# A change to a kernel

A Trainium2 kernel in raw Bass. Each change is traced through the code before it is run; then its result is given, and at the end why.

## The inputs

From the reference program:

~~~python
D_MODEL = 1024
BATCH = 1
SEQ = 256
DEPTH = 4
CHUNK = 64
N_MIXERS = 3
EPS = 1e-6
D_FF = 4 * D_MODEL
MEM_LEN = 256
X_HEADS = 4
X_HEAD_DIM = 256
X_WIDTH = X_HEADS * X_HEAD_DIM
SSM_D_INNER = 2 * D_MODEL
SSM_HEAD_DIM = 64
SSM_HEADS = SSM_D_INNER // SSM_HEAD_DIM
SSM_GROUPS = 8
SSM_HPG = SSM_HEADS // SSM_GROUPS
SSM_STATE = 128
SSM_CONV = 4
SSM_BC = SSM_GROUPS * SSM_STATE
SSM_CONV_DIM = SSM_D_INNER + 2 * SSM_BC
SSM_IN = SSM_D_INNER + SSM_CONV_DIM + SSM_HEADS + X_WIDTH
DIFF_HEADS = 8
DIFF_HEAD_DIM = 64
DIFF_V_DIM = 2 * DIFF_HEAD_DIM
DIFF_QK = DIFF_HEADS * 2 * DIFF_HEAD_DIM
DIFF_WIDTH = DIFF_HEADS * DIFF_V_DIM
DIFF_IN = 2 * DIFF_QK + DIFF_WIDTH + X_WIDTH
Q_BLOCK = 128
SGU_BLOCK = 128
SGU_GROUPS = 8
SGU_WIDTH = D_MODEL
SGU_GROUP_DIM = SGU_WIDTH // SGU_GROUPS
SGU_IN = 2 * SGU_WIDTH + X_WIDTH
N_SSM = (DEPTH + 2) // 3
N_DIFF = (DEPTH + 1) // 3
N_SGU = DEPTH // 3
kernel_name = 'hybrid_streaming_encoder_trunk'
~~~

The reference program's inputs, by name, type and shape:

~~~text
x: float32 [1, 256, 1024]
mem: float32 [1, 256, 1024]
norm_mix: float32 [4, 1024]
norm_ffn: float32 [4, 1024]
mem_norm: float32 [1024]
w_mem_kv: float32 [4, 1024, 2048]
xq_norm: float32 [4, 256]
xk_norm: float32 [4, 256]
w_ff1: float32 [4, 1024, 4096]
w_ff2: float32 [4, 4096, 1024]
w_in_ssm: float32 [2, 1024, 7200]
ssm_conv_w: float32 [2, 4, 4096]
ssm_conv_b: float32 [2, 4096]
ssm_dt_bias: float32 [2, 32]
ssm_a_log: float32 [2, 32]
ssm_d: float32 [2, 32]
ssm_gate_norm: float32 [2, 2048]
w_out_ssm: float32 [2, 3072, 1024]
w_in_diff: float32 [1, 1024, 4096]
diff_q_norm: float32 [1, 64]
diff_k_norm: float32 [1, 64]
diff_lq1: float32 [1, 64]
diff_lk1: float32 [1, 64]
diff_lq2: float32 [1, 64]
diff_lk2: float32 [1, 64]
diff_sub_norm: float32 [1, 128]
w_out_diff: float32 [1, 2048, 1024]
w_in_sgu: float32 [1, 1024, 3072]
sgu_v_norm: float32 [1, 1024]
sgu_w_s: float32 [1, 8, 128, 128]
sgu_b_s: float32 [1, 8, 128]
w_out_sgu: float32 [1, 2048, 1024]
~~~

## The kernel

This version passes the check below. Parts that the changes do not touch are left out, as marked.

~~~python
import math
from contextlib import ExitStack
import numpy as np
import concourse.bass as bass
from concourse import mybir
F32 = mybir.dt.float32
F32R = mybir.dt.float32r
I32 = mybir.dt.int32
ALU = mybir.AluOpType
ACT = mybir.ActivationFunctionType
AX = mybir.AxisListType
P = 128
D, SEQ, DEPTH, DFF = 1024, 256, 4, 4096
MEM = 256
TT = SEQ // P
XH, XD = 4, 256
DIN, SH, SG, SHD, SN, TAPS = 2048, 32, 8, 64, 128, 4
HPG = SH // SG
# ... lines 19 to 27 left out
RING = 4
AHEAD = 4
KIND = [i % 3 for i in range(DEPTH)]
# ... lines 31 to 40 left out
    _n += _w
NPC = _n
RW = {"dt_bias": 0, "a_log": 64, "ssm_d": 128, "lq1": 192, "lk1": 256, "lq2": 320, "lk2": 384}
NRW = 448
CN = {"ident": 0, "upto": 128, "after": 256, "dist": 384, "sgu_mask": 384 + 384}
NCN = CN["sgu_mask"] + 128
# ... lines 47 to 53 stand in the diff
    "x_add": (0, 1.5, 0), "sgu_sq": (1.2, 0, 0), "sgu_red": (0, 1.2, 0), "sgu_scale": (0, 1.0, 0), "sgu_mix": (0, 1.0, 0.86), "sgu_mask": (0, 1.2, 0),
}
LATE = 2.0
class Job:
    def __init__(self, plan, banks, act, dve):
        self.banks, self.readers = banks, (act, dve)
        self.done = self.act = self.dve = 0
        self.before = []
        for b in banks:
            old = plan.last.get(b)
            if old is not None and old not in self.before:
                assert old.is_read(), (b, len(plan.steps))
                self.before.append(old)
            plan.last[b] = self
    def is_read(self):
        return self.done and (self.act or not self.readers[0]) and (self.dve or not self.readers[1])
    def finish(self, plan):
        plan.n_jobs += 1
        self.done = plan.n_jobs
# ... lines 73 to 80 left out
class Plan:
    def __init__(self):
        self.steps, self.units, self.release = [], [], []
# ... lines 84 to 95 left out
    def step(self, kind, **kw):
        kw["kind"] = kind
        kw.setdefault("w", len(self.units))
        kw["low_later"] = self.low_later
        self.steps.append(kw)
        self.n[kind, "placed"] = self.n.get((kind, "placed"), 0) + 1
        a, d, p = COST.get(kind, (0, 0, 0))
        self.work(a, d, p)
        return kw
# ... lines 105 to 112 left out
        banks = (2 * self.pair, 2 * self.pair + 1)
        self.until(lambda: all(b not in self.last or self.last[b].is_read() for b in banks))
        return Job(self, banks, act, dve)
    def misc_job(self, act, dve, read=True):
        for _ in range(len(self.misc)):
            self.misc_at += 1
            bank = self.misc[self.misc_at % len(self.misc)]
            if bank not in self.last or self.last[bank].is_read():
                break
        job = Job(self, (bank,), act, dve)
        job.finish(self)
        if read:
            job.read_act(self)
            job.read_dve(self)
        return job
    def spawn(self, thread, delay=0):
        entry = [delay, thread, len(self.units), None]
        self.threads.append(entry)
        if delay == 0:
            self.advance(entry)
        return entry
# ... lines 134 to 161 left out
    def unit(self, form, src, weight, job, first, last, part, at=None, nf=0, then=None):
# ... lines 163 to 189 left out
        job = self.misc_job(True, True)
# ... lines 191 to 202 left out
        while self.turning in self.threads:
# ... lines 204 to 229 left out
        job = self.stream_job(True, True)
        self.block("nat", src, weight, col, job, lambda: self.row_norm(job, groups, r, dst, 4 * n, gain))
    def plain(self, form, src, weight, col, evac, **kw):
        job = self.stream_job(True, False)
# ... lines 234 to 254 left out
        job = self.misc_job(True, True, read=False)
# ... lines 256 to 271 left out
        job = self.misc_job(True, True)
# ... lines 273 to 280 left out
    def build(self):
        self.turning, self.ready, self.ready_at, self.v_act, self.x_halves = None, {}, {}, {}, (0, 0)
# ... lines 283 to 311 left out
        for i in range(DEPTH):
            kind, l = KIND[i], count[KIND[i]]
# ... lines 314 to 437 left out
    def ssm(self, i, l):
# ... lines 439 to 449 left out
        job = self.misc_job(False, True, read=False)
        job.done = 0
        self.n_jobs -= 1
        self.unit("dt", "hT", ("dt", l, 0), job, True, True, self.parts["hT"][3], then=lambda: self.spawn(self.dt_chain(i, l, job)))
        conv, xs_act, z_act = {}, {}, {}
        self.decay_act = None
        self.norm_ahead = True
        def silu(job, ft):
            yield 1, "conv"
            job.read_act(self)
            job.read_dve(self)
            self.step("conv", l=l, ft=ft, half=1, job=job)
            yield 2, "silu"
            conv[ft] = self.count("silu")
            self.step("silu", ft=ft, dve=job.dve)
            if ft < 16:
                yield 2 if ft == 4 else 1, "xs_turn"
                jobs = [self.misc_job(True, False) for _ in range(TT)]
                self.step("xs_turn", k=ft // 4, conv=conv[ft], jobs=jobs)
                xs_act[ft // 4] = jobs[-1].act
        def conv_block(ft):
            job = self.stream_job(True, True)
            def taps():
                if 0 < ft < 16:
                    self.until(lambda: ft // 4 - 1 in xs_act)
# ... lines 475 to 513 stand in the diff
                    yield 1
                self.step("ssd_o", g=g, n=n, h_act=jobs["H"].act, z_act=z_act[g // 2], job=self.misc_job(False, True))
                self.spawn(square(g), 1)
        def square(g):
            n = l * SG + g
            self.step("yg_square", g=g, n=n)
            if g in (3, 5, 7):
                self.spawn(group_norm({3: (0, 1, 2, 3), 5: (4, 5), 7: (6, 7)}[g]), 1)
            yield 1
        def group_norm(gs):
            n = self.count("gn")
            self.step("group_r", what=SSM, n=n, first=gs[0] * TT, count=len(gs) * TT, squares=("yg_sq", l * SG + gs[-1] + 1))
# ... lines 526 to 531 left out
        for what, k in (("bc", 16), ("bc", 24), ("xs", 0), ("z", 0), ("xs", 1), ("bc", 20), ("z", 1), ("bc", 28), ("q", 0), ("xs", 2), ("z", 2),
# ... lines 533 to 565 left out
        job = self.misc_job(True, False)
        self.step("decay", n=l + 1, job=job)
        self.decay_act = job.act
    def diff(self, i, l):
        w = ("w_in_diff", l)
        r = ("x", self.r_x)
        dv_act, o_act = {}, {}
# ... lines 573 to 599 left out
        def heads():
            for h in range(DH):
                while not self.turned(("dq", h // 4), ("dk", h // 4)) or h // 4 not in dv_act:
                    yield 1
                self.spawn(one(h))
                yield 4
# ... lines 606 to 683 left out
def bass_trunk(nc, A, out):
    plan = Plan()
    steps, NU = plan.steps, len(plan.units)
    ctx = ExitStack()
    with ctx:
        at = [-(-nc.sbuf_base // 64) * 64]
        def sb(name, shape, dt=F32, offset=None):
            size = -(-int(np.prod(shape[1:])) * (2 if dt == mybir.dt.bfloat16 else 4) // 32) * 32
            if offset is None:
                offset = at[0]
                at[0] += size
            return nc.alloc_sbuf_tensor_at(name, shape, dt, offset=offset)
# ... lines 696 to 701 left out
        o_act = here()
# ... lines 703 to 721 left out
        o_s2 = here()
# ... lines 723 to 730 left out
        assert here() <= nc.sbuf_usable_end, here() - nc.sbuf_usable_end
        bcT = sb("bcT", [P, 16, SEQ], F32, o_act)
        xs = sb("xs", [P, TT, DIN], F32, o_act + 24 * SEQ * 4)
        dqT = sb("dqT", [P, 8, SEQ], F32, o_act)
        dkT = sb("dkT", [P, 8, SEQ], F32, o_act + 8 * SEQ * 4)
        dv = sb("dv", [P, TT, D], F32, o_act + 24 * SEQ * 4)
# ... lines 737 to 744 stand in the diff
        rf = [sb("rf0", [P, 4 * SEQ], F32, o_s1), sb("rf1", [P, 4 * SEQ], F32, o_s2)]
# ... lines 746 to 754 stand in the diff
            assert cur[0] <= 272
            return st[:, cur[0] - n:cur[0]]
        ss_mem, ss_x, ss, ss_f = stat(4), stat(4), stat(2), stat(2)
        r_m, r_x, r_ff, r_m2, r_x2 = stat(2), stat(2), stat(2), stat(2), stat(2)
        ta, tb = stat(16), stat(16)
        ssn, r_nt = stat(16), stat(16)
# ... lines 761 to 764 left out
        expa, decay = stat(32), stat(64)
        dts = [xdt[:, 0, k // 4, 64 * (k % 4):64 * (k % 4) + 64] for k in range(8)]
        dt_keep = sb("dt_keep", [P, 128])
        dt_v, adt = dt_keep[:, 0:64], dt_keep[:, 64:128]
        dtT = sb("dtT", [P, SEQ], F32, o_s1)
        assert here() <= nc.sbuf_usable_end, here() - nc.sbuf_usable_end
        ps = ctx.enter_context(nc.psum_tensor("ps", [P, 8, 512], F32))
        def sem(name):
            return ctx.enter_context(nc.semaphore(name))
        raw_in = [sem(f"raw_in{s}") for s in range(RING)]
        w_hi, w_used = sem("w_hi"), sem("w_used")
        w_lo = [sem("w_lo_pool"), sem("w_lo_dve")]
# ... lines 777 to 782 stand in the diff
        act_chain, dve_chain = sem("act_chain"), sem("dve_chain")
        setup_done, expa_done = sem("setup_done"), sem("expa_done")
        sumsq, r_new, r_ffn_new, xn_new = sem("sumsq"), sem("r_new"), sem("r_ffn_new"), sem("xn_new")
# ... lines 786 to 792 stand in the diff
        sg_in, sg_w, sg_sq, sg_red, sg_v = sem("sg_in"), sem("sg_w"), sem("sg_sq"), sem("sg_red"), sem("sg_v")
        ready_sems = {"mem_in0": mem_in[0], "mem_in1": mem_in[1], "mem_in2": mem_in[2], "mem_in3": mem_in[3], "xn_new": xn_new, "mix_new": mix_new, "dve_free": dve_free}
        ident = consts[:, CN["ident"]:CN["ident"] + P]
        upto = consts[:, CN["upto"]:CN["upto"] + P]
        after = consts[:, CN["after"]:CN["after"] + P]
# ... lines 798 to 803 left out
        mem_cols = slice(PC["mem_norm"], PC["mem_norm"] + 8)
# ... lines 805 to 824 left out
        def _(sp):
# ... lines 826 to 828 left out
            def mem_part(m):
                c = slice(m * 2 * P, (m + 1) * 2 * P)
                sp.dma_start(mix[:, :, D + c.start:D + c.stop], m_in[:, :, c]).then_inc(mem_in[m], 16)
            def weights(u):
                sp.dma_start(raw[:, u % RING, :], A["wstream"][u]).then_inc(raw_in[u % RING], 16)
            g = mem_cols
            mem_part(0)
            sp.dma_start(raw[:, 0, 0:COLS], A["wstream"][0][:, 0:COLS]).then_inc(w0_in, 16)
            mem_part(1)
            sp.dma_start(raw[:, 0, COLS:UNIT], A["wstream"][0][:, COLS:UNIT]).then_inc(raw_in[0], 16)
# ... lines 839 to 842 left out
            weights(3)
            sp.dma_start(x[:, :, :], x_rows).then_inc(x_in, 16)
            sp.wait_ge(w_lo[plan.lo_on[0]], plan.lo_n[0])
            weights(RING)
            sp.dma_start(pc[:, 0:g.start], A["percol"][:, 0:g.start]).then_inc(pc_in, 16)
# ... lines 848 to 854 stand in the diff
            sp.wait_ge(dve_free, plan.x_halves[0])
            sp.dma_start(x_out[:, :, 0:half], x[:, :, 0:half]).then_inc(stored, 16)
            for t in range(TT):
                sp.wait_ge(tail_added, t + 1)
                sp.dma_start(x_out[:, t, half:D], x[:, t, half:D]).then_inc(stored, 16)
            sp.wait_ge(stored, 48)
        @block.gpsimd
        def _(pool):
            links = [0]
            low = [0]
            def link(ins):
                links[0] += 1
                ins.then_inc(pool_chain, 1)
                pool.wait_ge(pool_chain, links[0])
# ... lines 869 to 883 left out
            def over(a, groups, width):
                return a.unsqueeze(2).to_broadcast([P, groups, width])
            def heads(a, n=HPG):
                return a.rearrange("p (h c) -> p h c", h=n)
# ... lines 888 to 900 left out
            for s in steps:
# ... lines 902 to 911 left out
                elif k == "norm_r":
# ... lines 913 to 917 left out
                    if s["r"]:
                        y2 = {"m": r_m2, "x": r_x2}[s["r"][0]]
                        total = heads(ssn[:, 0:n], TT)
                        link(pool.tensor_tensor(total, total, over(y2, TT, n // TT), ALU.mult))
                    rsqrt(r_nt[:, 0:n], ssn[:, 0:n], COLS // s["groups"]).then_inc(rn_new, 1)
                elif k == "dt_soft":
# ... lines 924 to 930 left out
                        link(pool.tensor_scalar(acc, acc, 1.0 / o, None, ALU.add))
                    link(pool.tensor_tensor(acc, acc, z, ALU.mult))
                    link(pool.tensor_scalar(acc, acc, 2.0, None, ALU.mult))
                    link(pool.tensor_tensor(dt_v, acc, big, ALU.add))
                    pool.wait_ge(expa_done, s["expa"])
# ... lines 936 to 960 stand in the diff
                    pool.wait_ge(act_free, s["xs"])
                    for b in range(TT):
                        a = dt_v[:, b * SH + HPG * g:b * SH + HPG * (g + 1)]
                        ins = pool.tensor_tensor(heads(xdt[:, g % 2, b, :]), heads(xs[:, b, g * GW:(g + 1) * GW]), over(a, HPG, SHD), ALU.mult)
                    d = rw[:, RW["ssm_d"] + SH * s["l"] + HPG * g:RW["ssm_d"] + SH * s["l"] + HPG * (g + 1)]
                    for b in range(TT):
                        c = xs[:, b, g * GW:(g + 1) * GW]
                        ins = pool.tensor_tensor(heads(c), heads(c), over(d, HPG, SHD), ALU.mult)
                    ins.then_inc(xdt_new, 1)
                elif k == "group_r":
                    pool.wait_ge({"yg_sq": yg_sq, "act_free": act_free, "sg_red": sg_red}[s["squares"][0]], s["squares"][1])
# ... lines 972 to 975 left out
        def _(pe):
            def banks_free(job):
                for b in job.before:
                    if b.act:
                        pe.wait_ge(act_free, b.act)
                    if b.dve:
                        pe.wait_ge(dve_free, b.dve)
            def split(job):
                pe.wait_ge(act_free, job.act)
                pe.wait_ge(dve_free, job.dve)
# ... lines 986 to 991 left out
            for s in steps:
# ... lines 993 to 1069 left out
                elif k == "turn":
                    banks_free(s["job"])
                    pe.wait_ge(ready_sems[s["ready"][0]], s["ready"][1])
# ... lines 1073 to 1080 left out
                elif k == "nt_turn":
                    banks_free(s["job"])
                    pe.wait_ge(dve_free, s["nt"])
                    m, b = s["m"], s["job"].banks[0]
                    for f in range(2):
                        for t in range(TT):
                            mm = pe.transpose(ps[:, b, f * SEQ + t * P:f * SEQ + (t + 1) * P], nt[:, t, (2 * m + f) * P:(2 * m + f + 1) * P], ident)
                    mm.then_inc(job_done, 1)
                elif k == "dt_turn":
                    banks_free(s["job"])
                    pe.wait_ge(dve_free, s["dtT"])
                    for t in range(TT):
                        mm = pe.transpose(ps[:, s["job"].banks[0], t * SH:(t + 1) * SH], dtT[0:SH, t * P:(t + 1) * P], ident[0:SH, 0:SH])
                    mm.then_inc(job_done, 1)
                elif k == "decay":
                    banks_free(s["job"])
                    pe.wait_ge(consts_in, 16)
# ... lines 1098 to 1104 stand in the diff
                        banks_free(job)
                        for f in range(4):
                            mm = pe.transpose(ps[:, job.banks[0], f * P:(f + 1) * P], xsT[:, f, t * P:(t + 1) * P], ident)
                        mm.then_inc(job_done, 1)
# ... lines 1109 to 1122 stand in the diff
                        tok = slice(t * P, (t + 1) * P)
                        mm = pe.matmul(ps[:, jobs["C"].banks[0], tok], bcT[:, g, tok], bcT[:, 8 + g, tok], start=True, stop=True, skip_group_check=True)
# ... lines 1125 to 1131 stand in the diff
                    pe.wait_ge(xw_new, n + 1)
                    pe.wait_ge(act_free, s["bn"])
                    pe.matmul(ps[:, jobs["H"].banks[0], 0:GW], Bn[:, :], xw[:, :], start=True, stop=True).then_inc(job_done, 1)
                    for b in range(TT):
                        job = jobs["Y", b]
                        banks_free(job)
                        pe.wait_ge(m_new, 2 * n + b + 1)
                        for h in range(HPG):
                            c0 = h * P - (h % 2) * SHD
                            mm = pe.matmul(ps[:, job.banks[0], c0:c0 + P], E[:, b, h * P:(h + 1) * P],
                                           xdt[:, g % 2, b, (h // 2) * P:(h // 2 + 1) * P], start=True, stop=True, skip_group_check=True)
                        mm.then_inc(job_done, 1)
                elif k == "ssd_o":
                    g, job = s["g"], s["job"]
                    banks_free(job)
# ... lines 1147 to 1214 left out
        def _(act):
            links = [0]
            cast = [0]
            def link(ins):
                links[0] += 1
                ins.then_inc(act_chain, 1)
                act.wait_ge(act_chain, links[0])
            def cast_to(n):
                while cast[0] < min(n, NU):
                    u = cast[0]
                    act.wait_ge(raw_in[u % RING], 16 * (u // RING + 1))
                    if u >= RING:
                        kind, value = plan.release[u - RING]
                        act.wait_ge(w_used if kind == "used" else job_done, value)
                        act.wait_ge(w_lo[plan.lo_on[u - RING]], plan.lo_n[u - RING])
                    if u == 0:
                        act.activation(w_hi_t[:, 0, COLS:UNIT], raw[:, 0, COLS:UNIT], ACT.Copy).then_inc(w_hi, 1)
                    else:
                        act.activation(w_hi_t[:, u % RING, :], raw[:, u % RING, :], ACT.Copy).then_inc(w_hi, 1)
# ... lines 1234 to 1241 left out
            act.activation(junk[:, 0:P], ident, ACT.Copy).then_inc(act_chain, 1)
# ... lines 1243 to 1245 left out
            act.activation(w_hi_t[:, 0, 0:COLS], raw[:, 0, 0:COLS], ACT.Copy).then_inc(w_half, 1)
            act.wait_ge(gain_in, 16)
            for s in steps:
# ... lines 1249 to 1252 left out
                elif k == "sgu_load":
                    act.wait_ge(ff_lo, s["nf"])
                    act.dma_start(wsT[:, :, :], A["sgu_wT"]).then_inc(sg_in, 16)
                    act.dma_start(sgain[:, :], A["sgu_gain"].partition_broadcast(P)).then_inc(sg_in, 16)
                elif k == "lam":
                    act.wait_ge(setup_done, 2)
                    act.activation(lam, lam, ACT.Exp).then_inc(expa_done, 1)
                elif k == "expa":
                    act.wait_ge(rows_in, 16)
                    act.activation(expa[:, :], rw[:, RW["a_log"] + SH * s["l"]:RW["a_log"] + SH * (s["l"] + 1)], ACT.Exp).then_inc(expa_done, 1)
                elif k == "ssq":
# ... lines 1264 to 1267 left out
                    else:
# ... lines 1269 to 1272 left out
                        if s["x_dve"]:
                            act.wait_ge(dve_free, s["x_dve"])
# ... lines 1275 to 1281 left out
                elif k == "turn":
                    job, hi, g = s["job"], T[s["dst"]][0], gains(s)
                    b = job.banks[0]
                    act.wait_ge(job_done, job.done)
# ... lines 1286 to 1291 left out
                elif k == "nt_turn":
                    dst = {"kT": kT, "qT": qT, "dq": dqT, "dk": dkT}[s["dst"]]
                    act.wait_ge(job_done, s["job"].done)
# ... lines 1295 to 1303 left out
                elif k == "norm_sq":
                    job = s["job"]
                    act.wait_ge(job_done, job.done)
# ... lines 1307 to 1315 left out
                elif k == "evac":
# ... lines 1317 to 1321 left out
                    act.wait_ge(job_done, job.done)
# ... lines 1323 to 1325 left out
                elif k == "conv":
                    job, h = s["job"], s["half"]
                    dst = xsT if s["ft"] < 16 else bcT[:, s["ft"] - 16:s["ft"] - 12, :]
                    act.wait_ge(job_done, job.done)
                    for f in (2 * h, 2 * h + 1):
                        c = s["l"] * TAPS * 32 + 3 * 32 + s["ft"] + f
                        ins = act.activation(dst[:, f, :], ps[:, job.banks[h], (f % 2) * SEQ:(f % 2 + 1) * SEQ], ACT.Identity,
                                             bias=col("conv_b", s["l"] * 32 + s["ft"] + f), scale=col("conv_w", c))
                    ins.then_inc(act_free if h else conv_in, 1)
                elif k == "silu":
                    dst = xsT[:, :, :] if s["ft"] < 16 else bcT[:, s["ft"] - 16:s["ft"] - 12, :]
                    act.wait_ge(dve_free, s["dve"])
                    act.activation(dst, dst, ACT.Silu).then_inc(conv_out, 1)
                elif k == "dt_turn":
                    act.wait_ge(dt_abs, s["n"])
# ... lines 1341 to 1359 stand in the diff
                    act.activation(hst[:, :], ps[:, job.banks[0], 0:GW], ACT.Copy).then_inc(act_free, 1)
                elif k == "yg_square":
                    act.wait_ge(yg_new, s["n"] + 1)
                    for t in range(TT):
                        ins = act.activation(junk[:, 0:GW], mix[:, t, s["g"] * GW:(s["g"] + 1) * GW], ACT.Square,
# ... lines 1365 to 1367 left out
                    ins.then_inc(yg_sq, 1)
                    act.wait_ge(yg_sq, s["n"] + 1)
                elif k == "group_scale":
                    act.wait_ge(gr_new, s["gn"])
                    for t in range(TT):
                        m = mix[:, t, s["g"] * GW:(s["g"] + 1) * GW]
                        ins = act.activation(m, m, ACT.Copy, scale=r_y[:, TT * s["g"] + t:TT * s["g"] + t + 1])
# ... lines 1375 to 1384 left out
                elif k == "d_turn":
                    act.wait_ge(job_done, s["job"].done)
                    act.activation(daT[:, :], ps[:, s["job"].banks[0], 0:384], ACT.Copy).then_inc(act_free, 1)
                elif k == "d_av":
                    h, job = s["h"], s["job"]
                    act.wait_ge(job_done, job.done)
# ... lines 1391 to 1406 left out
                elif k == "x_exp":
                    n = s["n"]
                    act.wait_ge(dve_free, s["job"].dve)
# ... lines 1410 to 1414 left out
                elif k == "x_turn":
                    act.wait_ge(job_done, s["job"].done)
                    act.activation(xpT[:, s["n"] % 2, :], ps[:, s["job"].banks[0], :], ACT.Copy).then_inc(act_free, 1)
                elif k == "x_out":
                    act.wait_ge(job_done, s["job"].done)
                    t0 = CROSS0 + 2 * s["h"]
                    act.activation(act_hi[:, t0:t0 + 2, :].rearrange("p a b -> p (a b)"), ps[:, s["job"].banks[0], :], ACT.Copy).then_inc(act_free, 1)
                elif k == "relu2":
                    job, r = s["job"], rf[s["nf"] % 2]
                    act.wait_ge(job_done, job.done)
# ... lines 1425 to 1431 left out
                elif k == "ff_split":
                    act.wait_ge(ff_r, s["nf"])
                    t0 = 4 * s["b"] % 24
                    act.activation(act_hi[:, t0:t0 + 4, :].rearrange("p a b -> p (a b)"), rf[s["nf"] % 2][:, :], ACT.Copy).then_inc(ff_hi, 1)
            cast_to(NU)
        @block.vector
        def _(dve):
            links = [0]
            def link(ins):
                links[0] += 1
                ins.then_inc(dve_chain, 1)
                dve.wait_ge(dve_chain, links[0])
            def over(a, groups, width):
                return a.unsqueeze(2).to_broadcast([P, groups, width])
            def heads(a, n=HPG):
                return a.rearrange("p (h c) -> p h c", h=n)
            low = [0]
            def lo_to(n):
                while low[0] < min(n, NU):
                    u = low[0]
                    if u == 0:
                        dve.wait_ge(w_hi, 1)
                        dve.tensor_tensor(w_lo_t[:, 0, COLS:UNIT], raw[:, 0, COLS:UNIT], w_hi_t[:, 0, COLS:UNIT].bitcast(F32), ALU.subtract).then_inc(w_lo[1], 1)
# ... lines 1455 to 1461 left out
            dve.tensor_tensor(w_lo_t[:, 0, 0:COLS], raw[:, 0, 0:COLS], w_hi_t[:, 0, 0:COLS].bitcast(F32), ALU.subtract).then_inc(w0_lo, 1)
            dve.wait_ge(gain_in, 16)
            for s in steps:
# ... lines 1465 to 1476 left out
                elif k == "lam_dot":
                    dve.wait_ge(rows_in, 16)
                    for m in range(2):
                        a, b = RW["lq%d" % (m + 1)], RW["lk%d" % (m + 1)]
                        link(dve.tensor_tensor(rw[:, a:a + 64], rw[:, a:a + 64], rw[:, b:b + 64], ALU.mult))
                        dve.tensor_reduce(lam[:, m:m + 1], rw[:, a:a + 64], AX.X, ALU.add).then_inc(setup_done, 1)
# ... lines 1483 to 1492 left out
                elif k == "turn":
# ... lines 1494 to 1508 left out
                    ins.then_inc(dve_free, 1)
# ... lines 1510 to 1513 left out
                elif k == "norm_mul":
# ... lines 1515 to 1526 left out
                    ins.then_inc(dve_free, 1)
                elif k == "conv":
# ... lines 1529 to 1541 left out
                    if h:
                        ins.then_inc(dve_free, 1)
                elif k == "dt":
                    dve.wait_ge(job_done, s["job"].done)
                    dve.tensor_copy(dtT[0:SH, :], ps[0:SH, s["job"].banks[0], 0:SEQ]).then_inc(dve_free, 1)
                elif k == "dt_turn":
                    dve.wait_ge(rows_in, 16)
                    dve.wait_ge(job_done, s["job"].done)
                    raw_dt, acc, big = dts[0], dts[5], dts[6]
                    bias = rw[:, RW["dt_bias"] + SH * s["l"]:RW["dt_bias"] + SH * (s["l"] + 1)].unsqueeze(1).to_broadcast([P, TT, SH])
                    dve.tensor_tensor(heads(acc, TT), heads(ps[:, s["job"].banks[0], 0:2 * SH], TT), bias, ALU.add).then_inc(dve_free, 1)
                    dve.wait_ge(dve_free, s["job"].dve)
                    link(dve.tensor_scalar(big, acc, 0.0, None, ALU.max))
                    dve.scalar_tensor_tensor(out=raw_dt, in0=acc, scalar=-1.0, in1=acc, op0=ALU.mult, op1=ALU.max).then_inc(dt_abs, 1)
                elif k == "dt_soft":
# ... lines 1557 to 1559 left out
                elif k == "ssd_a":
                    jc = s["jobs"]["C"]
                    dve.wait_ge(job_done, jc.done)
                    dve.tensor_tensor(cbm[:, :, :], ps[:, jc.banks[0], 0:2 * P].rearrange("p (t c) -> p t c", t=TT),
                                      upto.unsqueeze(1).to_broadcast([P, TT, P]), ALU.mult).then_inc(dve_free, 1)
                elif k == "ssd_m":
                    g = s["g"]
                    dve.wait_ge(act_free, s["decay"])
                    dve.wait_ge(xdt_new, s["n"] + 1)
# ... lines 1569 to 1577 stand in the diff
                    g, jobs = s["g"], s["jobs"]
                    for b in range(TT):
                        c = xs[:, b, g * GW:(g + 1) * GW]
                        job = jobs["Y", b]
                        dve.wait_ge(job_done, job.done)
                        y = ps[:, job.banks[0], :].rearrange("p (h c) -> p h c", h=HPG)[:, :, 0:SHD]
                        dve.tensor_tensor(heads(c), y, heads(c), ALU.add).then_inc(dve_free, 1)
                        dve.wait_ge(dve_free, job.dve)
                elif k == "ssd_o":
                    g, job = s["g"], s["job"]
                    dve.wait_ge(job_done, job.done)
                    dve.tensor_tensor(heads(yo[:, :]), heads(ps[:, job.banks[0], 0:GW]),
                                      over(decay[:, SH + HPG * g:SH + HPG * (g + 1)], HPG, SHD), ALU.mult).then_inc(dve_free, 1)
                    dve.wait_ge(dve_free, job.dve)
                    c = xs[:, 1, g * GW:(g + 1) * GW]
# ... lines 1593 to 1597 left out
                    ins.then_inc(yg_new, 1)
# ... lines 1599 to 1605 left out
                elif k == "d_score":
                    h = s["h"]
                    dve.wait_ge(consts_in, 16)
                    for m, job in enumerate(s["jobs"]):
                        dve.wait_ge(job_done, job.done)
                        ins = dve.scalar_tensor_tensor(out=dS[:, h % 2, m, :], in0=dist, scalar=2.0 ** -(h + 1), in1=ps[:, job.banks[0], 0:384],
                                                       op0=ALU.mult, op1=ALU.add)
                        ins.then_inc(dve_free, 1)
                        dve.wait_ge(dve_free, job.dve)
# ... lines 1615 to 1633 left out
                elif k == "sgu_mask":
                    dve.wait_ge(consts_in, 16)
                    dve.wait_ge(sg_in, 32)
                    dve.tensor_tensor(wsT[:, :, :], wsT[:, :, :], sgu_mask.unsqueeze(1).to_broadcast([P, SGG, P]), ALU.mult).then_inc(sg_w, 1)
                elif k == "sgu_red":
# ... lines 1639 to 1641 left out
                    dve.tensor_reduce(ssy[:, 8 * nb:8 * nb + 8], heads(sq, 8), AX.X, ALU.add).then_inc(sg_red, 1)
# ... lines 1643 to 1651 left out
                elif k == "sgu_mix":
                    t, half, job = s["t"], s["half"], s["job"]
                    dve.wait_ge(act_free, s["u_act"])
                    dve.wait_ge(job_done, job.done)
# ... lines 1656 to 1660 left out
                    ins.then_inc(dve_free, 1)
                elif k == "x_score":
                    n = s["n"]
                    dve.wait_ge(job_done, s["job"].done)
                    q = 2 * (n % 2)
                    dve.tensor_reduce(xnb[:, q:q + 2], ps[:, s["job"].banks[0], :].rearrange("p (t m) -> p t m", t=TT), AX.X, ALU.max,
                                      negate=True).then_inc(dve_free, 1)
# ... lines 1668 to 1678 left out
                elif k == "x_out":
                    dve.wait_ge(act_free, s["job"].act)
                    t0 = CROSS0 + 2 * s["h"]
                    dve.tensor_tensor(act_lo[:, t0:t0 + 2, :].rearrange("p a b -> p (a b)"), ps[:, s["job"].banks[0], :],
                                      act_hi[:, t0:t0 + 2, :].rearrange("p a b -> p (a b)").bitcast(F32), ALU.subtract).then_inc(dve_free, 1)
                elif k == "relu2":
# ... lines 1685 to 1691 left out
                    ins.then_inc(dve_free, 1)
                    dve.wait_ge(dve_free, job.dve)
                    dve.scalar_tensor_tensor(out=r[:, :], in0=r[:, :], scalar=0.0, in1=r[:, :], op0=ALU.max, op1=ALU.mult).then_inc(ff_r, 1)
                elif k == "ff_split":
                    dve.wait_ge(ff_hi, s["nf"])
                    t0 = 4 * s["b"] % 24
                    dve.tensor_tensor(act_lo[:, t0:t0 + 4, :].rearrange("p a b -> p (a b)"), rf[s["nf"] % 2][:, :],
                                      act_hi[:, t0:t0 + 4, :].rearrange("p a b -> p (a b)").bitcast(F32), ALU.subtract).then_inc(ff_lo, 1)
                elif k == "x_add":
# ... lines 1701 to 1704 left out
                    if not tail:
                        dve.wait_ge(job_done, job.done)
                    for t in range(TT):
                        if tail and t == 0:
                            dve.wait_ge(tail_done, 1)
                        elif tail:
                            dve.wait_ge(job_done, job.done)
# ... lines 1712 to 1718 left out
                    if not tail:
                        ins.then_inc(dve_free, 1)
# ... lines 1721 to 1736 left out
def kernel(**inputs):
# ... lines 1738 to 1752 left out
    rows = np.concatenate([a[n].reshape(-1) for n in ("ssm_dt_bias", "ssm_a_log", "ssm_d", "diff_lq1", "diff_lk1", "diff_lq2", "diff_lk2")])
# ... lines 1754 to 1764 left out
~~~

## The check

Each version is built for the chip and then run in the instruction-level simulator with its race detector on. The run must end, and the outputs must be finite and agree with the reference within bounds. A version can fail by a data race, a semaphore race, a deadlock, NaN or inf, wrong values, a read of memory that it has not written, or a refusal by the build. The simulator fills memory that was never written with NaN and refuses most reads of bytes that still belong to an earlier tile.

## Change 1, to the kernel above

~~~diff
--- before.py
+++ after.py
@@ -47,7 +47,7 @@
 COST = {
     "turn": (0.85, 0.9, 0.45), "nt_turn": (0.85, 0, 0.45), "norm_sq": (1.9, 0, 0), "norm_red": (0, 1.2, 0), "norm_r": (0, 0, 0), "norm_mul": (0, 1.45, 0),
     "evac": (1.2, 0, 0), "conv": (1.0, 2.7, 0), "silu": (1.1, 0, 0), "xs_turn": (1.2, 0, 0.9), "dt": (0, 0.4, 0), "dt_turn": (0.3, 0.7, 0.2),
-    "dt_soft": (0, 0.8, 0), "decay": (0.3, 0, 0.4), "ssd_mv": (0, 0, 0), "ssd_xd": (0, 0, 0), "ssd_a": (1.5, 0.6, 2.25), "ssd_m": (0, 1.8, 0), "ssd_b": (0.4, 0.85, 2.15),
+    "dt_soft": (0, 0.8, 0), "decay": (0.3, 0, 0.4), "ssd_mv": (0, 0, 0), "ssd_xd": (0, 0, 0), "ssd_a": (1.5, 0.6, 0.55), "ssd_m": (0, 1.8, 0), "ssd_b": (0.4, 0.85, 2.15),
     "ssd_o": (0, 1.7, 0.43), "yg_square": (1.2, 0, 0), "group_scale": (0.8, 0, 0), "d_score": (0, 2.6, 1.3), "d_exp": (2.0, 0, 0), "d_norm": (0, 1.9, 0),
     "d_turn": (0.5, 0, 0.34), "d_av": (1.2, 0, 0.64), "o_scale": (0, 1.4, 0), "x_score": (0, 0.7, 1.72), "x_exp": (1.3, 0, 0), "x_norm": (0, 0.9, 0),
     "x_turn": (0.6, 0, 0.45), "x_out": (0.6, 0.7, 1.72), "relu2": (1.3, 2.6, 0), "ff_split": (1.06, 1.23, 0), "ssq": (1.5, 0, 0), "xn": (0, 1.5, 0),
@@ -475,39 +475,49 @@
                 self.step("conv", l=l, ft=ft, half=0, job=job, n=self.count("conv"))
                 self.spawn(silu(job, ft))
             self.block("feat", "hT", w, DIN + ft * P, job, taps)
-        def masked(g, done):
+        def rows(g):
             while self.decay_act is None:
                 yield 1
-            self.step("ssd_mv", g=g, l=l, n=l * SG + g, done=done)
-            ready["mv", g] = True
+            self.step("ssd_r", g=g, l=l, n=l * SG + g)
+            ready["r", g] = True
+        def gaps(g):
+            while ("r", g) not in ready:
+                yield 1
+            self.step("ssd_gap", g=g, l=l, n=l * SG + g, decay=self.decay_act)
+            ready["gap", g] = True
         def weighted(g):
-            while g // 2 not in xs_act or ("mv", g) not in ready or (g and ("xd", g - 1) not in ready):
+            while g // 2 not in xs_act or ("gap", g) not in ready or (g and ("xd", g - 1) not in ready):
                 yield 1
             self.step("ssd_xd", g=g, l=l, n=l * SG + g, xs=xs_act[g // 2])
             ready["xd", g] = True
         ready = {}
         def groups():
-            yield from masked(0, 0)
+            yield from rows(0)
+            self.spawn(rows(1))
+            yield 2
+            yield from gaps(0)
             yield from weighted(0)
+            done_y = (0, 0)
             for g in range(SG):
                 n = l * SG + g
                 yield 1, "ssd_a"
-                while ("mv", g) not in ready or ("xd", g) not in ready or 16 + g // 4 * 4 not in conv or 24 + g // 4 * 4 not in conv:
+                while ("gap", g) not in ready or ("xd", g) not in ready or 16 + g // 4 * 4 not in conv or 24 + g // 4 * 4 not in conv:
                     yield 1
                 jobs = {}
-                jobs["S", 0] = self.misc_job(True, False)
                 jobs["C"] = self.misc_job(False, True)
                 jobs["B"] = self.misc_job(True, False)
-                jobs["S", 1] = self.misc_job(True, False)
-                self.step("ssd_a", g=g, l=l, n=n, conv=max(conv[16 + g // 4 * 4], conv[24 + g // 4 * 4]), jobs=jobs)
+                self.step("ssd_a", g=g, l=l, n=n, conv=max(conv[16 + g // 4 * 4], conv[24 + g // 4 * 4]), jobs=jobs, done_y=done_y)
                 if g + 1 < SG:
-                    self.spawn(masked(g + 1, jobs["S", 1].done))
+                    self.spawn(gaps(g + 1))
                     self.spawn(weighted(g + 1), 1)
+                if g + 2 < SG:
+                    self.spawn(rows(g + 2), 1)
                 yield 1, "ssd_m"
                 self.step("ssd_m", g=g, n=n, jobs=jobs, decay=self.decay_act)
                 yield 2, "ssd_b"
                 bn = jobs["B"].act
                 jobs = {q: self.misc_job(q == "H", q != "H") for q in ("H", ("Y", 0), ("Y", 1))}
+                done_y = (jobs["Y", 0].done, jobs["Y", 1].done)
                 self.step("ssd_b", g=g, n=n, bn=bn, jobs=jobs)
                 yield 1, "ssd_o"
                 while g // 2 not in z_act:
@@ -737,8 +747,8 @@
         xp = sb("xp", [P, 2, 2 * SEQ], F32, o_hT)
         xpT = sb("xpT", [P, 2, 2 * SEQ], F32, o_hT + 4096)
         xsT = sb("xsT", [P, 4, SEQ], F32, o_s1)
-        mv_hi = sb("mv_hi", [P, TT, HPG * P], F32R, o_s2)
-        mv_lo = [sb("mv_lo0", [P, HPG * P], F32R, o_act + 22 * SEQ * 4), sb("mv_lo1", [P, HPG * P], F32R, o_act + (24 + 22) * SEQ * 4)]
+        gap = [[sb("gap00", [P, HPG * P], F32, o_s2), sb("gap01", [P, HPG * P], F32, o_s2 + 2048)],
+               [sb("gap10", [P, HPG * P], F32, o_act + 22 * SEQ * 4), sb("gap11", [P, HPG * P], F32, o_act + (24 + 22) * SEQ * 4)]]
         E = sb("E", [P, TT, HPG * P], F32, o_s2 + 4096)
         dS = sb("dS", [P, 2, 2, 384], F32, o_s2)
         daT = sb("daT", [P, 384], F32, o_s2 + 6144)
@@ -746,9 +756,9 @@
         wsT = sb("wsT", [P, SGG, P], F32, o_s1)
         sgain = sb("sgain", [P, D], F32, o_s2)
         o_free = o_rw + RW["lq1"] * 4
-        after_r = sb("after_r", [P, P], F32R, o_free)
-        adt_hi = sb("adt_hi", [P, 2 * SH], F32R, o_free + P * 4)
-        adt_lo = sb("adt_lo", [P, 2 * SH], F32, o_free + P * 4 + 2 * SH * 4)
+        csT = sb("csT", [P, P], F32, o_free)
+        cs = sb("cs", [P, TT * SH], F32, o_free + P * 4)
+        cs_rows = nc.dram_tensor("cs_rows", [2, TT * SH, P], F32, kind="Internal").ap()
         cur = [0]
         def stat(n):
             cur[0] += n
@@ -777,6 +787,7 @@
         job_done, act_free, dve_free = sem("job_done"), sem("act_free"), sem("dve_free")
         ident_in, gain_in, pc_in, consts_in, rows_in, x_in, stored = [sem(n) for n in ("ident_in", "gain_in", "pc_in", "consts_in", "rows_in", "x_in", "stored")]
         mem_in = [sem(f"mem_in{m}") for m in range(4)]
+        gap_in = [sem(f"gap_in{m}") for m in range(2)]
         zeros_in, w0_in, w_half, w0_lo = sem("zeros_in"), sem("w0_in"), sem("w_half"), sem("w0_lo")
         t0_hi, t0_lo = sem("t0_hi"), sem("t0_lo")
         tail_done, tail_added = sem("tail_done"), sem("tail_added")
@@ -786,7 +797,7 @@
         red_new, rn_new, pool_chain = sem("red_new"), sem("rn_new"), sem("pool_chain")
         conv_in, conv_out = sem("conv_in"), sem("conv_out")
         dt_abs, dt_exp, dt_den, adt_new = sem("dt_abs"), sem("dt_exp"), sem("dt_den"), sem("adt_new")
-        mv_new, m_new, xdt_new, xw_new, yg_new, yg_sq = [sem(n) for n in ("mv_new", "m_new", "xdt_new", "xw_new", "yg_new", "yg_sq")]
+        cs_out, gap_new, e_new, m_new, xdt_new, xw_new, yg_new, yg_sq = [sem(n) for n in ("cs_out", "gap_new", "e_new", "m_new", "xdt_new", "xw_new", "yg_new", "yg_sq")]
         gr_new, mix_new, x_pn = sem("gr_new"), sem("mix_new"), sem("x_pn")
         d_nb, d_p, d_a = sem("d_nb"), sem("d_p"), sem("d_a")
         ff_r, ff_hi, ff_lo = sem("ff_r"), sem("ff_hi"), sem("ff_lo")
@@ -848,7 +859,18 @@
             sp.dma_start(pc[:, g.stop:NPC], A["percol"][:, g.stop:NPC]).then_inc(pc_in, 16)
             sp.dma_start(rw[:, :], A["rows"].partition_broadcast(P)).then_inc(rows_in, 16)
             sp.dma_start(consts[:, P:], A["consts"][:, P:]).then_inc(consts_in, 16)
+            row_steps = [s for s in steps if s["kind"] == "ssd_r"]
             for u in range(RING + 1, NU):
+                while row_steps and row_steps[0]["w"] <= u - RING - 1:
+                    s = row_steps.pop(0)
+                    n = s["n"]
+                    sp.wait_ge(cs_out, 16 * (s["l"] + 1))
+                    if n > 1:
+                        sp.wait_ge(e_new, TT * (n - 1))
+                    for b in range(TT):
+                        r0 = b * SH + HPG * s["g"]
+                        r = cs_rows[s["l"], r0:r0 + HPG, :].rearrange("h c -> (h c)")
+                        sp.dma_start(gap[n % 2][b][:, :], r.partition_broadcast(P)).then_inc(gap_in[n % 2], 16)
                 sp.wait_ge(w_lo[plan.lo_on[u - RING]], plan.lo_n[u - RING])
                 weights(u)
             x_out = out.rearrange("a (t p) d -> p (a t) d", p=P)
@@ -936,25 +958,15 @@
                     ea = expa[:, :].unsqueeze(1).to_broadcast([P, TT, SH])
                     link(pool.tensor_tensor(heads(acc, TT), heads(dt_v, TT), ea, ALU.mult))
                     pool.tensor_scalar(adt, acc, -1.0, None, ALU.mult).then_inc(adt_new, 1)
-                elif k == "ssd_mv":
-                    g = s["g"]
-                    if g == 0:
-                        pool.wait_ge(consts_in, 16)
-                        pool.wait_ge(rows_in, 16)
-                        pool.wait_ge(setup_done, 2)
-                        pool.wait_ge(adt_new, s["l"] + 1)
-                        if s["l"] == 0:
-                            pool.tensor_copy(after_r[:, :], after)
-                        link(pool.tensor_copy(adt_hi[:, :], adt))
-                        link(pool.tensor_tensor(adt_lo[:, :], adt, adt_hi[:, :].bitcast(F32), ALU.subtract))
-                    else:
-                        pool.wait_ge(job_done, s["done"])
+                elif k == "ssd_gap":
+                    g, n = s["g"], s["n"]
+                    pool.wait_ge(act_free, s["decay"])
+                    pool.wait_ge(gap_in[n % 2], 32 * (n // 2 + 1))
                     for b in range(TT):
-                        c = slice(b * SH + HPG * g, b * SH + HPG * (g + 1))
-                        mask = upto.unsqueeze(1).to_broadcast([P, HPG, P])
-                        pool.tensor_tensor(heads(mv_hi[:, b, :]), mask, over(adt_hi[:, c].bitcast(F32), HPG, P), ALU.mult)
-                        ins = pool.tensor_tensor(heads(mv_lo[b][:, :]), mask, over(adt_lo[:, c], HPG, P), ALU.mult)
-                    ins.then_inc(mv_new, 1)
+                        for h in range(HPG):
+                            c, at_h = b * SH + HPG * g + h, gap[n % 2][b][:, h * P:(h + 1) * P]
+                            ins = pool.tensor_scalar(at_h, at_h, cs[:, c:c + 1], 0.0, ALU.subtract, ALU.min)
+                        ins.then_inc(gap_new, 1)
                 elif k == "ssd_xd":
                     g = s["g"]
                     pool.wait_ge(rows_in, 16)
@@ -1098,7 +1110,8 @@
                     pe.wait_ge(adt_new, s["n"])
                     b = s["job"].banks[0]
                     pe.matmul(ps[:, b, 0:SH], after, adt[:, 0:SH], start=True, stop=True)
-                    pe.matmul(ps[:, b, SH:2 * SH], upto, adt[:, SH:2 * SH], start=True, stop=True).then_inc(job_done, 1)
+                    pe.matmul(ps[:, b, SH:3 * SH], upto, adt, start=True, stop=True)
+                    pe.matmul(ps[0:TT * SH, b, P:2 * P], adt, upto, start=True, stop=True).then_inc(job_done, 1)
                 elif k == "xs_turn":
                     pe.wait_ge(conv_out, s["conv"])
                     for t, job in enumerate(s["jobs"]):
@@ -1109,14 +1122,6 @@
                 elif k == "ssd_a":
                     g, n = s["g"], s["n"]
                     jobs = s["jobs"]
-                    def decays(b):
-                        job = jobs["S", b]
-                        banks_free(job)
-                        o = ps[:, job.banks[0], :]
-                        pe.matmul(o, after_r[:, :], mv_hi[:, b, :], start=True, stop=False)
-                        pe.matmul(o, after_r[:, :], mv_lo[b][:, :], start=False, stop=True).then_inc(job_done, 1)
-                    pe.wait_ge(mv_new, n + 1)
-                    decays(0)
                     banks_free(jobs["C"])
                     pe.wait_ge(conv_out, s["conv"])
                     for t in range(TT):
@@ -1125,7 +1130,6 @@
                     mm.then_inc(job_done, 1)
                     banks_free(jobs["B"])
                     pe.transpose(ps[:, jobs["B"].banks[0], 0:P], bcT[:, g, 0:P], ident).then_inc(job_done, 1)
-                    decays(1)
                 elif k == "ssd_b":
                     g, n, jobs = s["g"], s["n"], s["jobs"]
                     banks_free(jobs["H"])
@@ -1341,19 +1345,27 @@
                     act.activation(dts[1], dts[0], ACT.Exp, scale=-1.0).then_inc(dt_exp, 1)
                 elif k == "decay":
                     act.wait_ge(job_done, s["job"].done)
-                    act.activation(decay[:, :], ps[:, s["job"].banks[0], 0:2 * SH], ACT.Exp).then_inc(act_free, 1)
+                    b = s["job"].banks[0]
+                    act.activation(decay[:, :].rearrange("p (a c) -> p a c", a=2), ps[:, b, 0:P].rearrange("p (a c) -> p a c", a=2)[:, :, 0:SH], ACT.Exp)
+                    act.wait_ge(setup_done, 2)
+                    act.activation(cs[:, :], ps[:, b, SH:3 * SH], ACT.Copy)
+                    act.activation(csT[0:TT * SH, :], ps[0:TT * SH, b, P:2 * P], ACT.Copy).then_inc(act_free, 1)
+                    act.wait_ge(act_free, s["job"].act)
+                    act.dma_start(cs_rows[s["n"] - 1], csT[0:TT * SH, :]).then_inc(cs_out, 16)
                 elif k == "xs_turn":
                     for t, job in enumerate(s["jobs"]):
                         act.wait_ge(job_done, job.done)
                         act.activation(xs[:, t, s["k"] * COLS:(s["k"] + 1) * COLS], ps[:, job.banks[0], :], ACT.Copy).then_inc(act_free, 1)
                 elif k == "ssd_a":
                     jobs = s["jobs"]
-                    act.wait_ge(job_done, jobs["S", 0].done)
-                    act.activation(E[:, 0, :], ps[:, jobs["S", 0].banks[0], :], ACT.Exp).then_inc(act_free, 1)
+                    n = s["n"]
+                    for b in range(TT):
+                        if s["done_y"][b]:
+                            act.wait_ge(job_done, s["done_y"][b])
+                        act.wait_ge(gap_new, TT * n + b + 1)
+                        act.activation(E[:, b, :], gap[n % 2][b][:, :], ACT.Exp).then_inc(e_new, 1)
                     act.wait_ge(job_done, jobs["B"].done)
                     act.activation(Bn[:, :], ps[:, jobs["B"].banks[0], 0:P], ACT.Copy).then_inc(act_free, 1)
-                    act.wait_ge(job_done, jobs["S", 1].done)
-                    act.activation(E[:, 1, :], ps[:, jobs["S", 1].banks[0], :], ACT.Exp).then_inc(act_free, 1)
                 elif k == "ssd_b":
                     job = s["jobs"]["H"]
                     act.wait_ge(job_done, job.done)
@@ -1569,9 +1581,8 @@
                     dve.tensor_tensor(heads(xw[:, :]), heads(xdt[:, g % 2, 0, :]), over(decay[:, HPG * g:HPG * (g + 1)], HPG, SHD), ALU.mult)\
                         .then_inc(xw_new, 1)
                     for b in range(TT):
-                        jc, js = s["jobs"]["C"], s["jobs"]["S", b]
-                        dve.wait_ge(dve_free, jc.dve)
-                        dve.wait_ge(act_free, js.act)
+                        dve.wait_ge(dve_free, s["jobs"]["C"].dve)
+                        dve.wait_ge(e_new, TT * s["n"] + b + 1)
                         dve.tensor_tensor(heads(E[:, b, :]), heads(E[:, b, :]), cbm[:, b, :].unsqueeze(1).to_broadcast([P, HPG, P]), ALU.mult)\
                             .then_inc(m_new, 1)
                 elif k == "ssd_b":
~~~

### Trace

1. The diff in order.
 - COST: PE cost of "ssd_a" 2.25 to 0.55; plan only.
 - Plan: `masked` becomes `rows` and `gaps`; jobs "S" 0 and 1 go; `done_y` is carried.
 - SBUF: `mv_hi`, `mv_lo` become `gap[2][2]`; `after_r`, `adt_hi`, `adt_lo` become `csT`, `cs`; DRAM `cs_rows` is new.
 - Semaphores: `gap_in[2]`, `cs_out`, `gap_new`, `e_new` in, `mv_new` out.
 - SP: row broadcasts inside the weight loop.
 - Pool: "ssd_gap" replaces "ssd_mv", whose `job_done` wait goes.
 - PE: "decay" gets three matmuls, "ssd_a" loses `decays`.
 - ACT: "decay" writes `decay`, `cs`, `csT` and a DMA; "ssd_a" takes exp of `gap`.
 - DVE: "ssd_m" waits on `e_new`.

2. Space. `gap[0]` fills o_s2 to o_s2+4096, as `mv_hi` did, and E starts at +4096. `gap[1]` takes tiles 22-23 and 46-47 of the act area; xs ends at tile 24+16=40. The free part of `rw` is 256 columns, 1024 bytes; csT takes 512 and cs 256. They fit.

3. Arithmetic. PE writes columns 0:32 with after·adt0, 32:96 with upto·adt, and rows 0:64 of 128:256 with adt.T·upto. The view of 0:128 as (2, 64)[:, :, 0:32] gives 0:32 and 64:96, the two former halves of `decay`. The old S[m,q] summed adt over m<k≤q; the new value is cs[q]-cs[m]. adt is negative, so `min` with 0 changes only q<m, which `cbm` zeroes. Exp stays at most 1. Values agree to fp32 rounding, with no overflow.

4. Does a second `start=True` in one bank spoil the first group? By the Trainium skill's PSUM page it clears written bits and not data. No group accumulates, so nothing is lost. All operands are F32; `adt` as stationary is [128, 64] with 64 output partitions. Pool's `tensor_scalar` touches SBUF only.

5. Who writes `cs` and `csT` first? ACT writes both after `setup_done` 2, which follows the `lam_dot` reads of those `rw` bytes. `act_free` rides on the last activation. ACT waits `act_free >= job.act` before the DMA. Pool waits `act_free >= s["decay"]`. SP waits `cs_out` 16 for l=0 and 32 for l=1, a full DMA count each time. At l=1 the rewrite of cs follows ACT's earlier waits on `gap_new` 16, so the Pool reads are over.

6. Counts of `gap_in`. n=0 puts 32 on gap_in[0], Pool waits 32. n=1 uses gap_in[1], 32. n=2 waits `e_new` 2 (both exps of n=0) and raises gap_in[0] to 64; Pool waits 32*(1+1)=64. n=9 waits `e_new` 16 and Pool waits 32*5=160. n=15 waits 28 and Pool waits 256. The next pair of increments starts only after the previous wait passed, so partial counts cannot mix. The DMA into gap[n%2] also follows the last ACT read of it.

7. Could SP block the weights for ever? A row step with w is issued at u = w+5, after weights to w+4 are issued and w_lo of unit w is awaited. For n=2 the `e_new` 2 it needs comes from ssd_a(0), placed at least one unit earlier; with AHEAD 4 the casts before that need units no later than those issued. gaps(0) stands two units after rows(0). The exact low call is left out. Later rows stand several units before their gaps. No cycle appears in the printed lines. The final SSM layer is followed by feed-forward units, so no row step is left at the loop's end.

8. E reuse. ACT waits `done_y[b]`, the Y matmul of the previous group, before overwriting E[:, b]. At g=0 the pair is (0, 0); for l=1 the old bytes were last used in the previous layers, and `gap_new` stands behind adt, dt and the whole earlier layer. DVE waits TT*n+b+1 before its product. Bn is rewritten after the B job, which PE runs after the earlier H. Job numbers C, B match PE order, and ACT makes one `act_free` increment for B.

9. The removed Pool wait. Old "ssd_mv" waited for S1 of g-1, which in PE order lies after ssd_b(g-2). It therefore also guarded `xdt[:, g % 2]`, read by PE in ssd_b(g-2) and rewritten by Pool in ssd_xd(g). What orders that now? gap_in for g descends from `e_new` of n-2, and ACT there waited only for Y of n-3. `act_free >= xs_act` may be much older. Neither direct chain suffices.

10. An indirect chain remains. ssd_o(g-2) comes at least one unit after ssd_b(g-2), ssd_a(g-1) another, and weighted(g) another: ssd_xd stands at w ≥ w_b+3. Low parts wait for `w_hi`, and ACT casts unit u only after `plan.release[u - RING]`, a PE completion. A Pool low part of any unit from w_b+4 to about w+3 would place PE past ssd_b(g-2). TensorE matmuls complete in program order by the Trainium skill, so the Y matmuls are then done; DVE's xw read precedes them through `xw_new`. That window has three units or more. Pool's share and its low call are left out, so this guard is likely, but not proven for every group.

11. gap[1] against cross outputs. `mv_lo` held the same bytes until ssd_a(7) too. ACT now reads gap, and the later x_out writes are by ACT behind `job_done` or by DVE behind `act_free`. At the start of layer 3 the DMA stands behind PE's decay, after feed-forward reads. This closes as far as printed order shows.

12. Weighing. Values, counts, space and the E handshake hold. The riskiest access is Pool's rewrite of `xdt[:, g % 2]`, closed only by the weight-release chain `act.wait_ge(w_used if kind == "used" else job_done, value)` through `w_hi`. If it fails, a data race is met first. A pass is the likelier forecast.

Verdict before the run: it passes the check (chance of passing: 63 in 100).

### Result

The version failed with a data race.

~~~text
RaceCondition: Single-core race (core 0)
WRITE(xdt_67) without proper synchronization with prior op READ(xdt_67) which is DVE instruction #148, but this WRITE is only synchronized with DVE instructions through #137.
Prior Instruction I-18882 : DVE TensorTensor wait:S[xdt_new]>=2 out=[dt.float32@xw_68_set:[[256, 128], [1, 256]]] in=[dt.float32@xdt_67_set+512:[[1024, 128], [1, 256]], dt.float32@stats_65_set+201:[[272, 128], [1, 4], [0, 64]]] op=AluOpType.mult  update:S[xw_new]++1
Current Instruction I-1533 :  PL TensorTensor wait:S[act_free]>=29 out=[dt.float32@xdt_67_set+512:[[1024, 128], [1, 256]]] in=[dt.float32@xs_73_set+768:[[4096, 128], [1, 256]], dt.float32@dt_keep_93_set+12:[[128, 128], [1, 4], [0, 64]]] op=AluOpType.mult 
~~~

## Trying a fix

Step 9 names it. The WRITE, `xs`+768 and `dt_keep`+12, is Pool's "ssd_xd" of g=3, behind `act_free` 29; the READ, `xdt`+512 with `xdt_new` 2, is DVE's `xw` product of g=1. A repair must order Pool after PE's Y jobs of g-2, themselves behind `xw_new`.

~~~diff
--- before.py
+++ after.py
@@ -486,8 +486,8 @@
             self.step("ssd_gap", g=g, l=l, n=l * SG + g, decay=self.decay_act)
             ready["gap", g] = True
-        def weighted(g):
+        def weighted(g, done):
             while g // 2 not in xs_act or ("gap", g) not in ready or (g and ("xd", g - 1) not in ready):
                 yield 1
-            self.step("ssd_xd", g=g, l=l, n=l * SG + g, xs=xs_act[g // 2])
+            self.step("ssd_xd", g=g, l=l, n=l * SG + g, xs=xs_act[g // 2], done=done)
             ready["xd", g] = True
         ready = {}
@@ -497,5 +497,5 @@
             yield 2
             yield from gaps(0)
-            yield from weighted(0)
+            yield from weighted(0, 0)
             done_y = (0, 0)
             for g in range(SG):
@@ -510,5 +510,5 @@
                 if g + 1 < SG:
                     self.spawn(gaps(g + 1))
-                    self.spawn(weighted(g + 1), 1)
+                    self.spawn(weighted(g + 1, done_y[1]), 1)
                 if g + 2 < SG:
                     self.spawn(rows(g + 2), 1)
@@ -969,4 +969,6 @@
                         ins.then_inc(gap_new, 1)
                 elif k == "ssd_xd":
+                    if s["done"]:
+                        pool.wait_ge(job_done, s["done"])
                     g = s["g"]
                     pool.wait_ge(rows_in, 16)
~~~

At the spawn for g+1, `done_y[1]` is still the second Y job of g-1, so Pool waits for the last PE reader of the slot; PE had waited `xw_new`, which covers the DVE read. The removed wait reached further down PE's order, and this job is placed before "ssd_xd", so a deadlock is unlikely. No semaphore count or space changes. What remains is a later fault hidden by this one, in the row DMAs or the next layer's reuse. Chance of passing: 84 in 100.

The patched version passed the check.

The pass confirms that the added wait removes the reported race and that no other fault stopped this build; the patched version was not run on a chip. It cures the fault: `job_done` of the second Y job of g-2 stands behind both Y matmuls and, through `xw_new`, behind DVE's read. One wait stands before the writes of both halves of the slot, so the first half also waits for the second Y job, which does not read it. The row DMAs, `gap` and the Pool "ssd_gap" stay. No other printed place needs the same mend.

## Why change 1 failed

The deciding rule is in the message itself: a write must be synchronized with the prior read of the same bytes. Before the change `pool.wait_ge(job_done, s["done"])` in "ssd_mv" supplied that order, for it waited for the S 1 job of g-1, which PE issued after "ssd_b" of g-2. The Trainium skill's overview says that engines run in parallel and that unsynced access to one memory is a real hazard, so a chip is exposed; whether wrong data appears there was not tested.

The trace in hindsight. Step 9 found the right lost guard and the right buffer. Step 10 then talked it away with "That window has three units or more", and step 12 turned a guard called "not proven for every group" into a forecast of a pass.

The assumption was that Pool has always performed the low part of some unit at or beyond w_b+4 before "ssd_xd". The printed code shows no such rule, and Pool's own low call is among the lines left out; the message shows that Pool's order did not cover the DVE read. `w_lo` has a Pool and a DVE semaphore, and in this kernel `plan.lo_on` chooses the DVE one for every unit. Even a cast of unit w_b+3 waits only for the release of w_b-1. The counts in step 6 hold.

The patched version puts a printed wait where the trace relied on distance.

To carry over. When a removed step carried a cross-engine wait, find every buffer that later steps on that engine rewrite, and show that each rewrite is still ordered after every earlier reader of those bytes. The order may come from a direct wait or through a chain of waits on other engines, but each link must hold for every group. Distance in the plan is not such a link, and neither is a wait that the engine may not have reached by then.
